# Sharing the low-part weight split between GPSIMD and the vector engine for the projection tiles of groups 1 to 7

A Trainium2 kernel in raw Bass, reviewed for correctness before it was run.

## The reference

~~~python
import math
import jax
import jax.numpy as jnp
from jax import lax
import numpy as np
D_MODEL = 2048
BATCH = 1
SEQ = 256
DEPTH = 1
HEAD_DIM = 128
D_MIX = D_MODEL
N_MIX_HEADS = D_MIX // HEAD_DIM
RET_HEADS = N_MIX_HEADS // 4
GDN_HEADS = (N_MIX_HEADS - RET_HEADS) // 2
MOBA_HEADS = N_MIX_HEADS - RET_HEADS - GDN_HEADS
RET_W = RET_HEADS * HEAD_DIM
GDN_W = GDN_HEADS * HEAD_DIM
MOBA_W = MOBA_HEADS * HEAD_DIM
IN_WIDTH = 4 * RET_W + 4 * GDN_W + 2 * GDN_HEADS + 4 * MOBA_W
RET_CHUNK = 128
GDN_CHUNK = 64
GDN_CONV = 4
MOBA_BLOCK = 256
MOBA_TOP_K = 3
MOBA_Q_BLOCK = 64
RMS_EPS = 1e-6
kernel_name = 'hymba_style_retention_gdn_moba_block'
def rms_norm(x, w):
    x32 = x.astype(jnp.float32)
    y = x32 * lax.rsqrt(jnp.mean(x32 * x32, axis=-1, keepdims=True) + RMS_EPS)
    return (y * w).astype(x.dtype)
def l2_norm(x):
    x32 = x.astype(jnp.float32)
    return (x32 * lax.rsqrt(jnp.sum(x32 * x32, axis=-1, keepdims=True) + RMS_EPS)).astype(x.dtype)
def to_heads(t, n_heads):
    b, s, _ = t.shape
    return t.reshape(b, s, n_heads, -1).transpose(0, 2, 1, 3)
def from_heads(t):
    b, h, s, d = t.shape
    return t.transpose(0, 2, 1, 3).reshape(b, s, h * d)
def causal_depthwise_conv(x, w):
    k, c = w.shape
    return lax.conv_general_dilated(x, w[:, None, :].astype(x.dtype), window_strides=(1,),
                                    padding=[(k - 1, 0)], dimension_numbers=('NWC', 'WIO', 'NWC'),
                                    feature_group_count=c)
def retention(q, k, v):
    in_dtype = v.dtype
    q, k, v = (t.astype(jnp.float32) for t in (q, k, v))
    b, h, s, d = q.shape
    c = RET_CHUNK
    n = s // c
    q = q.reshape(b, h, n, c, d)
    k = k.reshape(b, h, n, c, d)
    v = v.reshape(b, h, n, c, d)
    log_gamma = jnp.log1p(-jnp.exp2(-5.0 - jnp.arange(h, dtype=jnp.float32)))[:, None]
    pos = jnp.arange(c, dtype=jnp.float32)
    diff = pos[:, None] - pos[None, :]
    decay_mat = jnp.where(diff >= 0, jnp.exp(jnp.maximum(diff, 0.0) * log_gamma[:, :, None]), 0.0)
    scores = jnp.einsum('bhncd,bhnsd->bhncs', q, k) * decay_mat[None, :, None]
    intra = jnp.einsum('bhncs,bhnse->bhnce', scores, v)
    k_w = k * jnp.exp((c - 1 - pos) * log_gamma)[None, :, None, :, None]
    kv = jnp.einsum('bhncd,bhnce->nbhde', k_w, v)
    chunk_decay = jnp.exp(c * log_gamma)[:, :, None]
    def step(state, kv_n):
        return state * chunk_decay + kv_n, state
    _, s_prev = lax.scan(step, jnp.zeros((b, h, d, d), jnp.float32), kv)
    q_w = q * jnp.exp((pos + 1.0) * log_gamma)[None, :, None, :, None]
    cross = jnp.einsum('bhncd,nbhde->bhnce', q_w, s_prev)
    return (intra + cross).reshape(b, h, s, d).astype(in_dtype)
def gated_delta_rule(q, k, v, g, beta):
    in_dtype = v.dtype
    q, k, v, g, beta = (t.astype(jnp.float32) for t in (q, k, v, g, beta))
    b, h, s, d = q.shape
    c = GDN_CHUNK
    n = s // c
    q = q.reshape(b, h, n, c, d)
    k = k.reshape(b, h, n, c, d)
    v = v.reshape(b, h, n, c, d)
    g_cum = jnp.cumsum(g.reshape(b, h, n, c), axis=-1)
    beta = beta.reshape(b, h, n, c)
    causal = jnp.tril(jnp.ones((c, c), dtype=bool))
    strict = jnp.tril(jnp.ones((c, c), dtype=bool), -1)
    decay = jnp.exp(jnp.where(causal, g_cum[..., :, None] - g_cum[..., None, :], -jnp.inf))
    k_beta = k * beta[..., None]
    m = jnp.where(strict, jnp.einsum('bhncd,bhnsd->bhncs', k_beta, k) * decay, 0.0)
    rhs = jnp.concatenate([k_beta * jnp.exp(g_cum)[..., None], v * beta[..., None]], axis=-1)
    wu = lax.linalg.triangular_solve(m + jnp.eye(c, dtype=jnp.float32), rhs, left_side=True,
                                     lower=True, unit_diagonal=True)
    w, u = wu[..., :d], wu[..., d:]
    qk = jnp.einsum('bhncd,bhnsd->bhncs', q, k) * decay
    q_g = q * jnp.exp(g_cum)[..., None]
    g_last = g_cum[..., -1]
    k_g = k * jnp.exp(g_last[..., None] - g_cum)[..., None]
    def step(state, inp):
        q_n, k_n, w_n, u_n, qk_n, gl_n = inp
        v_new = u_n - jnp.einsum('bhcd,bhde->bhce', w_n, state)
        o = jnp.einsum('bhcd,bhde->bhce', q_n, state) + jnp.einsum('bhcs,bhse->bhce', qk_n, v_new)
        state = state * jnp.exp(gl_n)[..., None, None] + jnp.einsum('bhcd,bhce->bhde', k_n, v_new)
        return state, o
    xs = tuple(jnp.moveaxis(t, 2, 0) for t in (q_g, k_g, w, u, qk, g_last))
    _, o = lax.scan(step, jnp.zeros((b, h, d, d), jnp.float32), xs)
    return jnp.moveaxis(o, 0, 2).reshape(b, h, s, d).astype(in_dtype)
def moba_attention(q, k, v):
    b, h, s, d = q.shape
    n_blocks = -(-s // MOBA_BLOCK)
    s_pad = n_blocks * MOBA_BLOCK
    pad = ((0, 0), (0, 0), (0, s_pad - s), (0, 0))
    q, k, v = jnp.pad(q, pad), jnp.pad(k, pad), jnp.pad(v, pad)
    k_blocks = k.reshape(b, h, n_blocks, MOBA_BLOCK, d)
    v_blocks = v.reshape(b, h, n_blocks, MOBA_BLOCK, d)
    k_mean = jnp.mean(k_blocks.astype(jnp.float32), axis=3)
    k_sel = min(MOBA_TOP_K, n_blocks)
    scale = d ** -0.5
    slopes = jnp.exp2(-8.0 * jnp.arange(1, h + 1, dtype=jnp.float32) / h)
    bi = jnp.arange(b)[:, None, None, None]
    hi = jnp.arange(h)[None, :, None, None]
    blk_off = jnp.arange(MOBA_BLOCK)
    def one_query_block(i):
        start = i * MOBA_Q_BLOCK
        own = start // MOBA_BLOCK
        qc = lax.dynamic_slice_in_dim(q, start, MOBA_Q_BLOCK, axis=2)
        qpos = start + jnp.arange(MOBA_Q_BLOCK)
        gate = jnp.einsum('bhqd,bhnd->bhqn', qc.astype(jnp.float32), k_mean)
        gate = jnp.where(jnp.arange(n_blocks) < own, gate, -jnp.inf)
        gval, gidx = lax.top_k(gate, k_sel)
        sel_ok = jnp.isfinite(gval)
        k_g = k_blocks[bi, hi, gidx]
        kpos = gidx[..., None] * MOBA_BLOCK + blk_off
        dist_sel = (qpos[None, None, :, None, None] - kpos).astype(jnp.float32)
        s_sel = (jnp.einsum('bhqd,bhqjsd->bhqjs', qc, k_g).astype(jnp.float32) * scale
                 - slopes[None, :, None, None, None] * dist_sel)
        s_sel = jnp.where(sel_ok[..., None], s_sel, -jnp.inf)
        own_k = lax.dynamic_slice_in_dim(k, own * MOBA_BLOCK, MOBA_BLOCK, axis=2)
        own_v = lax.dynamic_slice_in_dim(v, own * MOBA_BLOCK, MOBA_BLOCK, axis=2)
        own_pos = own * MOBA_BLOCK + blk_off
        dist_own = (qpos[:, None] - own_pos[None, :]).astype(jnp.float32)
        s_own = (jnp.einsum('bhqd,bhsd->bhqs', qc, own_k).astype(jnp.float32) * scale
                 - slopes[:, None, None] * dist_own)
        s_own = jnp.where(own_pos[None, :] <= qpos[:, None], s_own, -jnp.inf)
        logits = jnp.concatenate([s_sel.reshape(b, h, MOBA_Q_BLOCK, k_sel * MOBA_BLOCK), s_own], axis=-1)
        p = jax.nn.softmax(logits, axis=-1)
        p_sel = p[..., :k_sel * MOBA_BLOCK].reshape(b, h, MOBA_Q_BLOCK, k_sel, MOBA_BLOCK)
        p_own = p[..., k_sel * MOBA_BLOCK:]
        v_g = v_blocks[bi, hi, gidx]
        o = jnp.einsum('bhqjs,bhqjsd->bhqd', p_sel, v_g) + jnp.einsum('bhqs,bhsd->bhqd', p_own, own_v)
        return o.astype(q.dtype)
    out = lax.map(one_query_block, jnp.arange(s_pad // MOBA_Q_BLOCK))
    out = jnp.moveaxis(out, 0, 2).reshape(b, h, s_pad, d)
    return out[:, :, :s]
def hybrid_layer(x, norm_w, w_in, conv_w, a_log, dt_bias, ret_norm_w, gdn_norm_w, q_norm_w, k_norm_w, w_out):
    h = rms_norm(x, norm_w)
    proj = jnp.einsum('btd,de->bte', h, w_in)
    sizes = (RET_W,) * 4 + (3 * GDN_W, GDN_W, GDN_HEADS, GDN_HEADS) + (MOBA_W,) * 4
    offsets = [int(o) for o in np.cumsum(sizes)[:-1]]
    rq, rk, rv, rg, gqkv, gz, ga, gb, mq, mk, mv, mz = jnp.split(proj, offsets, axis=-1)
    o_ret = retention(to_heads(rq, RET_HEADS), to_heads(rk, RET_HEADS) * HEAD_DIM ** -0.5,
                      to_heads(rv, RET_HEADS))
    y_ret = from_heads(rms_norm(o_ret, ret_norm_w[:, None, :])) * jax.nn.silu(rg)
    qkv = jax.nn.silu(causal_depthwise_conv(gqkv, conv_w))
    gq, gk, gv = jnp.split(qkv, 3, axis=-1)
    gq = l2_norm(to_heads(gq, GDN_HEADS)) * HEAD_DIM ** -0.5
    gk = l2_norm(to_heads(gk, GDN_HEADS))
    gv = to_heads(gv, GDN_HEADS)
    beta = jax.nn.sigmoid(gb.astype(jnp.float32)).transpose(0, 2, 1)
    g = (-jnp.exp(a_log.astype(jnp.float32))
         * jax.nn.softplus(ga.astype(jnp.float32) + dt_bias.astype(jnp.float32))).transpose(0, 2, 1)
    o_gdn = gated_delta_rule(gq, gk, gv, g, beta)
    y_gdn = from_heads(rms_norm(o_gdn, gdn_norm_w)) * jax.nn.silu(gz)
    mq = rms_norm(to_heads(mq, MOBA_HEADS), q_norm_w)
    mk = rms_norm(to_heads(mk, MOBA_HEADS), k_norm_w)
    o_moba = moba_attention(mq, mk, to_heads(mv, MOBA_HEADS))
    y_moba = from_heads(o_moba) * jax.nn.silu(mz)
    y = jnp.concatenate([y_ret, y_gdn, y_moba], axis=-1)
    return x + jnp.einsum('bte,ed->btd', y, w_out).astype(x.dtype)
def setup_inputs(seed: int = 0) -> dict:
    key = jax.random.key(seed)
    ks = jax.random.split(key, 12)
    f32 = jnp.float32
    x = jax.random.normal(ks[0], (BATCH, SEQ, D_MODEL), f32)
    norm_w = 1.0 + 0.02 * jax.random.normal(ks[1], (DEPTH, D_MODEL), f32)
    w_in = jax.random.normal(ks[2], (DEPTH, D_MODEL, IN_WIDTH), f32) * D_MODEL ** -0.5
    conv_w = jax.random.normal(ks[3], (DEPTH, GDN_CONV, 3 * GDN_W), f32) * GDN_CONV ** -0.5
    a_log = jnp.log(jax.random.uniform(ks[4], (DEPTH, GDN_HEADS), f32, minval=1.0, maxval=16.0))
    dt = jnp.exp(jax.random.uniform(ks[5], (DEPTH, GDN_HEADS), f32,
                                    minval=math.log(1e-3), maxval=math.log(0.1)))
    dt_bias = dt + jnp.log(-jnp.expm1(-dt))
    ret_norm_w = 1.0 + 0.02 * jax.random.normal(ks[6], (DEPTH, RET_HEADS, HEAD_DIM), f32)
    gdn_norm_w = 1.0 + 0.02 * jax.random.normal(ks[7], (DEPTH, HEAD_DIM), f32)
    q_norm_w = 1.0 + 0.02 * jax.random.normal(ks[8], (DEPTH, HEAD_DIM), f32)
    k_norm_w = 1.0 + 0.02 * jax.random.normal(ks[9], (DEPTH, HEAD_DIM), f32)
    w_out = jax.random.normal(ks[10], (DEPTH, D_MIX, D_MODEL), f32) * D_MIX ** -0.5
    return {'x': x, 'norm_w': norm_w, 'w_in': w_in, 'conv_w': conv_w, 'a_log': a_log,
            'dt_bias': dt_bias, 'ret_norm_w': ret_norm_w, 'gdn_norm_w': gdn_norm_w,
            'q_norm_w': q_norm_w, 'k_norm_w': k_norm_w, 'w_out': w_out}
def reference(x, norm_w, w_in, conv_w, a_log, dt_bias, ret_norm_w, gdn_norm_w, q_norm_w, k_norm_w, w_out):
    for layer in range(DEPTH):
        x = hybrid_layer(x, norm_w[layer], w_in[layer], conv_w[layer], a_log[layer], dt_bias[layer],
                         ret_norm_w[layer], gdn_norm_w[layer], q_norm_w[layer], k_norm_w[layer],
                         w_out[layer])
    return x
_drawn_inputs = setup_inputs
def setup_inputs(seed=0):
    import zlib
    import numpy as np
    out = dict(_drawn_inputs(seed))
    spreads = {}
    factors = {'norm_w': 3.392, 'ret_norm_w': 8.0, 'gdn_norm_w': 8.0, 'q_norm_w': 8.0, 'k_norm_w': 8.0}
    for name, (base, spread) in spreads.items():
        noise = np.random.default_rng([zlib.crc32(name.encode()), seed]).standard_normal(out[name].shape)
        drawn = base * np.exp(spread * noise) if base else spread * noise
        out[name] = jnp.asarray(drawn.astype(out[name].dtype))
    for name, factor in factors.items():
        out[name] = (out[name] * factor).astype(out[name].dtype)
    return out
~~~

## The kernel before

This version passed the check below.

Parts that the change does not touch are left out, as marked.

~~~python
from contextlib import ExitStack
import numpy as np
import concourse.bass as bass
from concourse import mybir
F32 = mybir.dt.float32
F32R = mybir.dt.float32r
ALU = mybir.AluOpType
ACT = mybir.ActivationFunctionType
AX = mybir.AxisListType
P = 128
D = 2048
T = 256
C = T // P
KC = D // P
RET, GDN, MOBA = 4, 6, 6
RET_COL = 0
GDN_COL = 4 * RET * P
AB_COL = GDN_COL + 4 * GDN * P
MOBA_COL = AB_COL + 2 * GDN
AB = 2 * GDN
EPS = 1e-6
SCALE = float(P) ** -0.5
CONV = 4
PAD = CONV - 1
TK = 2
TPH = KC // TK
UPT = 4 * TK
HEADS = RET + GDN + MOBA
GROUPS = HEADS + D // 512
NRAW, NSPLIT, LEAD = 8, 4, 3
TILES = GROUPS * TPH
PAIRS = [("gdn", 0), ("gdn", 1), ("gdn", 2), ("ret", 0), ("ret", 1), ("moba", 0), ("moba", 1), ("moba", 2)]
Y_BLOCK = {"ret": 0, "gdn": RET, "moba": RET + GDN}
POOL_LO = (0, 2)
LOW_AT = 4
LEVELS = 7
HALF = P // 2
HALVES = [(0, 0), (2, HALF), (1, 0), (3, HALF), (0, HALF), (2, 0), (1, HALF), (3, 0)]
K_ID, K_UP, K_ONE = 0, P, 2 * P
K_POW = 3 * P
K_FIRST = K_POW + 8
K_LEVEL = K_FIRST
K_DECAY = K_LEVEL + (LEVELS - 2) * HALF
K_DIST = K_DECAY + RET * P
K_FIRST_T = K_DIST + 3 * P
K_STACK = K_FIRST_T + HALF
K_KDEC = K_STACK + HALF
K_QDEC = K_KDEC + RET
K_COLS = K_QDEC + RET
R_NORM = 0
R_CONV = R_NORM + KC
R_RET = R_CONV + CONV * 3 * GDN
R_GDN = R_RET + RET
R_Q = R_GDN + 1
R_K = R_Q + 1
R_ROWS = R_K + 1
START = -14
U_GDN = {"gram": START, "ktr": 12, "vtok": 36, "t5": 60, "x6": 64, "y6": 68, "v0": 72, "s1": 77, "ks": 81, "v1": 86, "o": 91,
         "tr": 109}
for _l in range(1, LEVELS - 1):
    U_GDN[f"x{_l}"] = 12 * _l - 8
    U_GDN[f"y{_l}"] = 12 * _l - 4
U_FIRST = 100
LATE = 8
U_RET = {"gram": START + 2, "s1": -4, "qs": 4, "o": 4, "tr": 24}
U_MOBA = {"nrm": START + 2, "bc": 2, "score": 8, "pt": 26, "o": 34}
def constants():
    t = np.zeros((P, K_COLS), np.float64)
    p, c = np.arange(P)[:, None], np.arange(P)[None, :]
    t[:, K_ID:K_ID + P] = p == c
    t[:, K_UP:K_UP + P] = p <= c
    t[:, K_ONE:K_ONE + P] = 1
    c2 = np.arange(HALF)[None, :]
    for l in range(1, LEVELS - 1):
        b = 2 ** l
        t[:, K_LEVEL + (l - 1) * HALF:K_LEVEL + l * HALF] = ((p // b) % 2 == 1) & (c2 // b == p % HALF // b - 1)
    for h in range(RET):
        lg = np.log1p(-2.0 ** (-5.0 - h))
        t[:, K_DECAY + h * P:K_DECAY + (h + 1) * P] = np.where(c >= p, np.exp(np.maximum(c - p, 0) * lg), 0) * SCALE
        t[:, K_KDEC + h] = np.exp((P - 1 - np.arange(P)) * lg) * SCALE
        t[:, K_QDEC + h] = np.exp((np.arange(P) + 1) * lg)
    t[:, K_FIRST_T:K_FIRST_T + HALF] = np.where((c2 % 2 == 1) & (p % HALF == c2 - 1), -1, 0)
    t[:, K_STACK:K_STACK + HALF] = p % HALF == c2
    s = np.arange(2 * P)[None, :]
    t[:, K_DIST:K_DIST + P] = np.where(c <= p, c - p, -1e30)
    t[:, K_DIST + P:K_DIST + 3 * P] = np.where(s <= p + P, s - p - P, -1e30)
    t[:, K_POW:K_POW + 8] = -0.5
    return t.astype(np.float32)
def layer(nc, x, norm_w, w_in, conv_w, a_log, dt_bias, ret_norm_w, gdn_norm_w, q_norm_w, k_norm_w, w_out,
          table, out):
    ctx = ExitStack()
    with ctx:
        def sb(name, shape, dt=F32):
            return ctx.enter_context(nc.sbuf_tensor(name, shape, dt))
        sems = {}
        def S(name):
            if name not in sems:
                sems[name] = ctx.enter_context(nc.semaphore(name))
            return sems[name]
        w_raw = sb("w_raw", [P, NRAW, TK * 512])
        w_hi = sb("w_hi", [P, NSPLIT, TK * 512], F32R)
        w_lo = sb("w_lo", [P, NSPLIT, TK * 512], F32R)
        hT = sb("hT", [P, KC, 2, T], F32R)
        yT = sb("yT", [P, KC, 2, T], F32R)
        cst = sb("cst", [P, K_COLS])
        prow = sb("prow", [R_ROWS, P])
        pcol = sb("pcol", [P, R_ROWS])
        raw = sb("raw", [P, 2, 4, PAD + T])
        cv = sb("cv", [P, 2 * 3 * T])
        th = sb("th", [P, 2 * 3 * T])
        kq = sb("kq", [P, 2, C, 2, P])
        sq = sb("sq", [P, 2, C, 2, P])
        vT = sb("vT", [P, 2, T])
        zg = sb("zg", [P, 2, 2, T])
        dd = sb("dd", [P, 4, P])
        ee = sb("ee", [P, 4, P])
        er = sb("er", [P, 4, P])
        mT = sb("mT", [P, 4, P])
        aT = sb("aT", [P, 4, P])
        vr = sb("vr", [P, 4, P])
        ktok = sb("ktok", [P, 2, P])
        gm = sb("gm", [P, 4, HALF])
        gs = sb("gs", [P, 4, HALF])
        gt = sb("gt", [P, 4, P])
        xs = sb("xs", [P, 4, HALF])
        sq_o = sb("sq_o", [P, P])
        v0 = sb("v0", [P, 2, P])
        v0s = sb("v0s", [P, 2, P])
        v1 = sb("v1", [P, 2, P])
        st = sb("st", [P, 2, P])
        os_ = sb("os", [P, 2, C, P])
        on = sb("on", [P, 2, C, P])
        yf = sb("yf", [P, 2, T])
        ab = sb("ab", [P, 16, C, GDN])
        wab_hi = sb("wab_hi", [P, KC, AB], F32R)
        wab_lo = sb("wab_lo", [P, KC, AB], F32R)
        bias = sb("bias", [P, 2, GDN])
        sm = sb("sm", [P, 128])
        pj = [ctx.enter_context(nc.psum_tensor(f"pj{s}", [P, 512], F32)) for s in range(4)]
        mx_all = ctx.enter_context(nc.psum_tensor("mx", [P, 4, 512], F32))
# ... lines 141 to 165 left out
        def place(t, r):
            g, q = t // TPH, t % TPH
            if g == 0:
                return r // TK, q * TK + r % TK
            return q // 2, q % 2 * UPT + r
        def block_of(tile, g, s, r):
            if g == 0:
# ... lines 173 to 176 left out
        def lo_count(n, vec):
            v = sum(q < n for q in POOL_LO)
            return n - v if vec else v
        def wait_lo(eng, n):
            if n not in POOL_LO:
                eng.wait_ge(S("lo_vec"), lo_count(n + 1, True))
            else:
                eng.wait_ge(S("lo_pool"), lo_count(n + 1, False))
        def wait_used(eng, n):
            g, q = n // TPH, n % TPH
            if g == 0 and q < TPH - 1:
                eng.wait_ge(S("tile_used"), q + 1)
            elif g < HEADS and (g == 0 or q % 2):
                eng.wait_ge(S("proj_done"), 4 * g + q // 2 + 1)
            elif g < HEADS:
                eng.wait_ge(S("tile_used"), TPH - 1 + (g - 1) * TPH // 2 + q // 2 + 1)
            elif q < TPH - 1:
                eng.wait_ge(S("tile_used"), TPH - 1 + (HEADS - 1) * TPH // 2 + (TPH - 1) * (g - HEADS) + q + 1)
            else:
                eng.wait_ge(S("out_psum"), 2 * (g + 1 - HEADS))
        def finished(v):
# ... lines 198 to 200 left out
            if g == 0:
                return (0, (rest - 57) // 2) if rest >= 57 and rest % 2 else None
            return (g, rest // 16) if rest % 16 == 15 else None
        def conv_at(h, i):
            at = (3 * h + i) * T
            return cv[:, at:at + T]
        def low_part(eng, n, name):
            eng.wait_ge(S("hi_done"), n + 1)
            eng.tensor_tensor(w_lo[:, n % NSPLIT, :], w_raw[:, n % NRAW, :],
# ... lines 210 to 212 left out
        def _(sp):
# ... lines 214 to 216 left out
            def load(n):
                group, q = n // TPH, n % TPH
                rows = slice(q * TK * P, (q + 1) * TK * P)
                if n >= NRAW:
# ... lines 221 to 224 left out
                if group < HEADS:
                    kind, j = PAIRS[group // 2]
                    heads = {"gdn": GDN, "ret": RET, "moba": MOBA}[kind]
                    col = {"gdn": GDN_COL, "ret": RET_COL, "moba": MOBA_COL}[kind]
                    h = 2 * j + group % 2
                    if group == 0:
# ... lines 231 to 235 left out
                    else:
                        s = q // 2
                        rows = slice(q % 2 * UPT * P, (q % 2 + 1) * UPT * P)
                        src = w_in[0, rows, col + (s * heads + h) * P:col + (s * heads + h + 1) * P].rearrange("(k p) c -> p k c", p=P)
                        dst = w_raw[:, n % NRAW, :].rearrange("p (k c) -> p k c", k=UPT)
                        for k in range(0, UPT, UPT // TK):
                            sp.dma_start(dst[:, k:k + UPT // TK], src[:, k:k + UPT // TK]).then_inc(S(f"w_in{n % NRAW}"), 16)
                else:
                    g = group - HEADS
# ... lines 245 to 253 left out
            for n in range(TILES):
                load(n)
                group = n // TPH - 1 - HEADS
                if group >= 0 and n % TPH == 3:
                    load_x(2 * group)
                    load_x(2 * group + 1)
# ... lines 260 to 273 left out
        def _(act):
# ... lines 275 to 280 left out
            def raw_free(g, s):
                p, h = g // 2, g % 2
                if p == 0:
                    return
                kind, j = PAIRS[p - 1]
                if s == 3:
                    act.wait_ge(S("zg"), p)
                elif kind == "gdn":
                    act.wait_ge(S("conv_v" if s == 2 else "conv_kq"), 2 * j + h + 1)
                elif kind == "ret":
                    act.wait_ge(S("o_psum" if s == 0 else "r_vtok"), p if s == 0 else j + 1)
                else:
# ... lines 293 to 297 left out
            def first_tap(g, s):
                p, h = g // 2, g % 2
                j = PAIRS[p][1]
                act.wait_ge(S("evac"), 4 * g + s + 1)
                if j and s < 2:
                    act.wait_ge(S("silu_kq"), 4 * (j - 1) + 2 * h + 2)
                elif j:
# ... lines 305 to 307 left out
            def send(n):
                g, c = n // 2, n % 2
                act.wait_ge(S("out_ready"), n + 1)
                act.dma_start(out[0, c * P:(c + 1) * P, g * 512:(g + 1) * 512],
                              sq[:, n % 2].rearrange("p c k t -> p (c k t)")).then_inc(S(f"out_sent{n % 2}"), 16)
            pos = [0]
            def advance(u):
                for v in range(pos[0], min(u, 64 * GROUPS)):
                    if finished(v):
                        g, s = finished(v)
                        evacuate(g, s)
                        if 0 < g < GDN and s < 3:
                            first_tap(g, s)
                    if v % UPT == 0 and v // UPT + LEAD < TILES:
                        high_part(v // UPT + LEAD)
                    if v > 64 * HEADS and v % 64 == 0:
                        send(2 * (v // 64 - HEADS) - 2)
                        send(2 * (v // 64 - HEADS) - 1)
                pos[0] = max(pos[0], u)
            act.wait_ge(S("x0_in"), 16)
            act.activation(junk_a,
# ... lines 329 to 333 left out
            for k in range(KC):
# ... lines 335 to 337 left out
                if k == 1 or k == 3:
                    high_part(k // 2 + 1)
                if k % 2 and k >= 5:
                    advance(UPT * (k // 2 - 1))
            act.wait_ge(S("wab_in"), 16)
            act.activation(wab_hi[:, :, :], wab[:, :, :], ACT.Copy).then_inc(S("wab_hi_done"), 1)
# ... lines 344 to 386 left out
            def mix_gdn(p, j, base):
                U = {k: base + v for k, v in U_GDN.items()}
# ... lines 389 to 391 left out
                act.activation(th3[:, :, 2], cv3[:, :, 2], ACT.Tanh, scale=0.5).then_inc(S("tanh_v"), 1)
                advance(max(U["x1"], 128 * (p + 1) + 1))
                gate_tanh(p)
                advance(U["ktr"] + 2)
# ... lines 396 to 413 left out
                    act.activation(gt[a:a + HALF, :, a:a + HALF], gs[a:a + HALF, :, :], ACT.Copy).then_inc(S("gt_wide"), 1)
                if more:
                    decay_exp(j + 1)
                advance(U["v0"] + 1)
                act.wait_ge(S("v0s"), 2 * j + 2)
                for h in range(2):
                    act.activation(v0[:, h, :], mx[3][:, h * P:(h + 1) * P], ACT.Copy,
                                   scale=sm[:, 124 + 2 * h:125 + 2 * h]).then_inc(S("v0"), 1)
                advance(U["s1"] + 1)
                act.wait_ge(S("s1_psum"), j + 1)
                act.activation(st[:, :, :], mx[1][:, 0:2 * P].rearrange("p (h c) -> p h c", h=2), ACT.Copy).then_inc(S("st"), 1)
                advance(U["v1"])
                act.wait_ge(S("v1_psum"), j + 1)
                for h in range(2):
                    act.activation(v1[:, h, :], mx[1][:, (2 + h) * P:(3 + h) * P], ACT.Copy,
                                   scale=sm[:, 125 + 2 * h:126 + 2 * h]).then_inc(S("v1"), 1)
                advance(U["o"] + 1)
                act.wait_ge(S("o_psum"), p + 1)
                act.activation(os_[:, :, :, :], mx[2][:, :].rearrange("p (h c e) -> p h c e", h=2, c=C), ACT.Copy).then_inc(S("os"), 1)
                squares(p)
                if more:
                    square_first(j + 1)
                    advance(base + 103)
                    tanh_kq(j + 1, 1)
                    square_second(j + 1)
                advance(U["tr"] + 4)
                split_y(p, Y_BLOCK["gdn"] + 2 * j)
            def squares(p):
                act.wait_ge(S("os_full"), p + 1)
                for n in range(4):
                    act.wait_ge(S("os_sq"), 4 * p + n) if 4 * p + n else None
                    act.activation(sq_o[:, :], os_[:, n // 2, n % 2, :], ACT.Square,
                                   accum_out=sm[:, 48 + n:49 + n]).then_inc(S("os_sq"), 1)
            def mix_ret(p, j, base):
                U = {k: base + v for k, v in U_RET.items()}
                advance(U["gram"] + 2)
                act.wait_ge(S("r_vtok"), j + 1)
                act.activation(vr[:, :, :], four(mx[1][:, :]), ACT.Copy).then_inc(S("r_vr"), 1)
                for h in range(2):
                    act.activation(ktok[:, h, :], mx[2][:, h * P:(h + 1) * P], ACT.Copy,
                                   scale=cst[:, K_KDEC + 2 * j + h:K_KDEC + 2 * j + h + 1]).then_inc(S("r_ktok"), 1)
                advance(U["s1"])
                act.wait_ge(S("r_s1_psum"), j + 1)
                act.activation(st[:, :, :], mx[3][:, 0:2 * P].rearrange("p (h c) -> p h c", h=2), ACT.Copy).then_inc(S("r_st"), 1)
                advance(base + 1)
                gate_tanh(p)
                advance(U["o"] + 2)
                act.wait_ge(S("o_psum"), p + 1)
                act.activation(os_[:, :, :, :], mx[2][:, :].rearrange("p (h c e) -> p h c e", h=2, c=C), ACT.Copy).then_inc(S("os"), 1)
                squares(p)
                advance(U["tr"])
                split_y(p, Y_BLOCK["ret"] + 2 * j)
            def mix_moba(p, j, base):
                U = {k: base + v for k, v in U_MOBA.items()}
                lg = th[:, 0:6 * P].rearrange("p (h c) -> p h c", h=2)
                pr = th[:, 6 * P:12 * P].rearrange("p (h c) -> p h c", h=2)
                advance(U["nrm"])
                for h in range(2):
                    act.wait_ge(S("m_tr"), 2 * j + h + 1)
                    act.activation(sq[:, h].rearrange("p c k t -> p (c k t)"), mx[(3, 2)[h]][:, :], ACT.Square).then_inc(S("m_sq"), 1)
                act.wait_ge(S("m_vtok"), j + 1)
                act.activation(vr[:, :, :], four(mx[1][:, :]), ACT.Copy).then_inc(S("m_vr"), 1)
                advance(base + 1)
                gate_tanh(p)
                advance(U["score"])
                act.wait_ge(S("score"), j + 1)
                for h in range(2):
                    for c in range(C):
                        a, b = (0, P) if c == 0 else (P, 3 * P)
                        act.activation(lg[:, h, a:b], mx[(0, 3)[h]][:, a:b], ACT.Copy,
                                       scale=sm[:, 64 + 4 * h + c:65 + 4 * h + c]).then_inc(S("m_lg"), 1)
                for n in range(4):
                    h, c = n // 2, n % 2
                    a, b = (0, P) if c == 0 else (P, 3 * P)
                    act.wait_ge(S("m_max"), 4 * j + n + 1)
                    act.activation(pr[:, h, a:b], lg[:, h, a:b], ACT.Exp, bias=sm[:, 72 + n:73 + n],
                                   accum_out=sm[:, 76 + n:77 + n]).then_inc(S("m_exp"), 1)
                advance(U["pt"])
                act.wait_ge(S("pt_psum"), 2 * j + 1)
                act.activation(kq[:, 0].rearrange("p c k t -> p (c k t)")[:, 0:3 * P], mx[2][:, 0:3 * P], ACT.Copy).then_inc(S("pt_a"), 1)
                advance(U["o"])
                split_y(p, Y_BLOCK["moba"] + 2 * j)
            tanh_kq(0, 0)
            advance(U_FIRST + 4)
            decay_exp(0)
            square_first(0)
            tanh_kq(0, 1)
            square_second(0)
            for p, (kind, j) in enumerate(PAIRS):
                {"gdn": mix_gdn, "ret": mix_ret, "moba": mix_moba}[kind](p, j, 128 * (p + 1) + (LATE if p == 0 else 0))
            advance(64 * GROUPS)
            send(6)
            send(7)
            act.wait_ge(S("out_sent0"), 64)
            act.wait_ge(S("out_sent1"), 64)
        @block.gpsimd
        def _(pool):
            def power(dst, src, n):
                return pool.tensor_tensor(sm[:, dst:dst + n], sm[:, src:src + n], cst[:, K_POW:K_POW + n], ALU.pow)
            pool.memset(raw[:, :, :, 0:PAD], 0.0).then_inc(S("pad_zero"), 1)
            pool.memset(gt[:, :, :], 0.0).then_inc(S("wide_zero"), 1)
            pool.wait_ge(S("cst_in"), 16)
            pool.wait_ge(S("ms_done"), 1)
            power(6, 4, 2).then_inc(S("rstd_done"), 1)
            for n in POOL_LO:
                low_part(pool, n, "lo_pool")
            def split_y(p, y0):
                pool.wait_ge(S("y_hi"), p + 1)
                pool.tensor_tensor(yT[:, y0:y0 + 2, 1, :], yf[:, :, :], yT[:, y0:y0 + 2, 0, :].bitcast(F32),
                                   ALU.subtract).then_inc(S("y_lo"), 1)
            def rms_power(p):
                pool.wait_ge(S("o_ms"), p + 1)
                power(56, 52, 4).then_inc(S("o_pow"), 1)
            def mix_gdn(p, j):
                pool.wait_ge(S("g_nk"), j + 1)
                power(32, 24, 4).then_inc(S("g_pow"), 1)
                pool.wait_ge(S("g_norm"), j + 1)
                power(36, 28, 4).then_inc(S("g_pow"), 1)
                rms_power(p)
                split_y(p, Y_BLOCK["gdn"] + 2 * j)
            def mix_ret(p, j):
                rms_power(p)
                split_y(p, Y_BLOCK["ret"] + 2 * j)
            def mix_moba(p, j):
                pool.wait_ge(S("m_norm"), j + 1)
                power(64, 80, 8).then_inc(S("m_pow"), 1)
                split_y(p, Y_BLOCK["moba"] + 2 * j)
            for p, (kind, j) in enumerate(PAIRS):
                {"gdn": mix_gdn, "ret": mix_ret, "moba": mix_moba}[kind](p, j)
        @block.vector
        def _(dve):
            pos = [0]
            def residual(n):
                g, c = n // 2, n % 2
                dve.wait_ge(S("out_psum"), n + 1)
                dve.wait_ge(S(f"xr_in{n % 3}"), 16 * (n // 3 + 1))
                if n >= 2:
                    dve.wait_ge(S(f"out_sent{n % 2}"), 16 * (n // 2))
                dve.tensor_tensor(sq[:, n % 2].rearrange("p c k t -> p (c k t)"), pj[n % 4][:, :],
                                  cv[:, (n % 3) * 512:(n % 3 + 1) * 512], ALU.add).then_inc(S("out_ready"), 1)
            def advance(u):
                for v in range(pos[0], min(u, 64 * GROUPS)):
                    n = v // UPT + LEAD
                    if v % UPT == LOW_AT and n < TILES:
                        low_part(dve, n, "lo_vec")
                    if v > 64 * HEADS and v % 64 == 0:
                        residual(2 * (v // 64 - HEADS) - 2)
                        residual(2 * (v // 64 - HEADS) - 1)
                pos[0] = max(pos[0], u)
            for c in range(C):
                dve.wait_ge(S(f"x{c}_in"), 16)
                if c:
                    dve.wait_ge(S("ss_vec"), c)
                dve.scalar_tensor_tensor(junk_v, x_sb[:, c, 1024:], 1.0, x_sb[:, c, 1024:], ALU.mult, ALU.mult,
                                         accum_out=sm[:, 2 * c + 1:2 * c + 2]).then_inc(S("ss_vec"), 1)
            dve.wait_ge(S("ss_vec"), C)
            dve.wait_ge(S("ss_act"), C)
            halves = sm[:, 0:4].rearrange("p (c h) -> p c h", h=2)
            dve.tensor_tensor(sm[:, 8:10], halves[:, :, 0], halves[:, :, 1], ALU.add).then_inc(S("ss2"), 1)
            dve.wait_ge(S("ss2"), 1)
            dve.tensor_scalar(sm[:, 4:6], sm[:, 8:10], 1.0 / D, EPS, ALU.mult, ALU.add).then_inc(S("ms_done"), 1)
            dve.wait_ge(S("norm_psum"), 1)
            dve.tensor_copy(pcol[:, 0:KC], mx[3][:, 0:KC]).then_inc(S("norm_cols"), 1)
            dve.wait_ge(S("rstd_psum"), 1)
            dve.tensor_copy(rstd_row, mx[3][:, 0:T]).then_inc(S("rstd_row"), 1)
            dve.wait_ge(S("rstd_row"), 1)
            def norm_two(b):
                dve.wait_ge(S("hT_psum"), b + 1)
                if b >= 6:
                    dve.wait_ge(S("h_hi"), 2 * (b - 6) + 2)
                    dve.wait_ge(S("h_lo"), 2 * (b - 6) + 2)
                dve.tensor_tensor(h_tmp(2 * b, 2).rearrange("p (k t) -> p k t", k=2),
                                  (pj + mx)[b][:, :].rearrange("p (k t) -> p k t", k=2),
                                  rstd_row.unsqueeze(1).broadcast_to([P, 2, T]), ALU.mult).then_inc(S("h_tmp"), 1)
            norm_two(0)
            norm_two(1)
            for k in range(KC):
                dve.wait_ge(S("h_hi"), k + 1)
                dve.scalar_tensor_tensor(hT[:, k, 1, :], h_tmp(k), pcol[:, R_NORM + k:R_NORM + k + 1],
                                         hT[:, k, 0, :].bitcast(F32), ALU.mult, ALU.subtract).then_inc(S("h_lo"), 1)
                if k == 1:
                    low_part(dve, 1, "lo_vec")
                if k % 2 and k // 2 + 2 < KC // 2:
                    norm_two(k // 2 + 2)
                if k % 2:
                    advance(UPT * (k // 2))
            dve.wait_ge(S("wab_hi_done"), 1)
            dve.tensor_tensor(wab_lo[:, :, :], wab[:, :, :], wab_hi[:, :, :].bitcast(F32), ALU.subtract).then_inc(S("wab_lo_done"), 1)
            advance(66)
            conv_step = [0]
            th3, cv3 = (b[:, :].rearrange("p (h s t) -> p h s t", h=2, s=3) for b in (th, cv))
            def conv(j, h, s):
                dst = conv_at(h, {0: 1, 1: 0, 2: 2}[s])
                dve.wait_ge(S("tap"), 6 * j + 3 * h + s + 1)
                for k in range(1, CONV):
                    tap = pcol[:, R_CONV + k * 3 * GDN + s * GDN + 2 * j + h:][:, 0:1]
                    if k > 1:
                        conv_step[0] += 1
                        ins.then_inc(S("conv_step"), 1)
                        dve.wait_ge(S("conv_step"), conv_step[0])
                    ins = dve.scalar_tensor_tensor(dst, raw[:, h, s, k:k + T], tap, dst, ALU.mult, ALU.add)
                ins.then_inc(S(("conv_q", "conv_kq", "conv_v")[s]), 1)
            dve.wait_ge(S("params_psum"), 1)
            dve.tensor_copy(pcol[:, KC:], mx[2][:, KC:R_ROWS]).then_inc(S("param_cols"), 1)
            dve.wait_ge(S("param_cols"), 1)
            dve.wait_ge(S("cst_in"), 16)
            dve.wait_ge(S("cst_in2"), 16)
            for sec in range(3):
                conv(0, 0, sec)
            steps = [0]
            def link(ins):
                steps[0] += 1
                ins.then_inc(S("ab_step"), 1)
                dve.wait_ge(S("ab_step"), steps[0])
            def over_chunks(ap):
                return ap.unsqueeze(1).broadcast_to([P, C, GDN])
            dve.wait_ge(S("bias_in"), 2 * 16)
            dve.wait_ge(S("tanh_b"), 1)
            link(dve.tensor_tensor(ab[:, A_Z], mx[1][:, 0:2 * AB].rearrange("p (c h) -> p c h", c=C)[:, :, 0:GDN],
                                   over_chunks(bias[:, 1, :]), ALU.add))
            link(dve.tensor_scalar(ab[:, A_T1], ab[:, A_Z], -1.0, None, ALU.mult))
            dve.tensor_tensor(ab[:, A_T1], ab[:, A_Z], ab[:, A_T1], ALU.min).then_inc(S("negabs_z"), 1)
            dve.wait_ge(S("exp_z"), 1)
            dve.tensor_scalar(ab[:, A_U], ab[:, A_E], 1.0, None, ALU.add).then_inc(S("one_plus"), 1)
            dve.wait_ge(S("one_plus"), 1)
            link(dve.tensor_scalar(ab[:, A_T2], ab[:, A_U], 1.0, None, ALU.subtract))
            link(dve.tensor_tensor(ab[:, A_T2], ab[:, A_E], ab[:, A_T2], ALU.subtract))
            link(dve.reciprocal(ab[:, A_T3], ab[:, A_U]))
            link(dve.tensor_tensor(ab[:, A_T2], ab[:, A_T2], ab[:, A_T3], ALU.mult))
            dve.wait_ge(S("ln_u"), 1)
            link(dve.tensor_tensor(ab[:, A_T2], ab[:, A_T2], ab[:, A_L], ALU.add))
            link(dve.scalar_tensor_tensor(ab[:, A_T2], ab[:, A_Z], 0.0, ab[:, A_T2], ALU.max, ALU.add))
            dve.wait_ge(S("expa_done"), 1)
            link(dve.tensor_tensor(ab[:, A_T2], ab[:, A_T2], over_chunks(sm[:, 16:16 + GDN]), ALU.mult))
# ... lines 648 to 660 left out
            def gate(p):
                dve.wait_ge(S("tanh_z"), p + 1)
                dve.scalar_tensor_tensor(zg[:, p % 2, :, :], zg[:, p % 2, :, :], 1.0, raw[:, :, 3, PAD:], ALU.add, ALU.mult).then_inc(S("zg"), 1)
            def mean_square(p, gdn):
                dve.wait_ge(S("os_sq"), 4 * p + 4)
                if gdn:
                    dve.tensor_tensor(sm[:, 104:108], sm[:, 48:52], sm[:, 112:116], ALU.mult).then_inc(S("o_ms0"), 1)
                    dve.wait_ge(S("o_ms0"), p + 1)
                    dve.tensor_scalar(sm[:, 52:56], sm[:, 104:108], EPS, None, ALU.add).then_inc(S("o_ms"), 1)
                else:
                    dve.tensor_scalar(sm[:, 52:56], sm[:, 48:52], 1.0 / P, EPS, ALU.mult, ALU.add).then_inc(S("o_ms"), 1)
            def norm_out(p, gdn):
                dve.wait_ge(S("o_pow"), p + 1)
                if gdn:
                    dve.tensor_tensor(sm[:, 60:64], sm[:, 56:60], sm[:, 108:112], ALU.mult).then_inc(S("o_fac"), 1)
                else:
# ... lines 677 to 694 left out
            def mix_gdn(p, j, base):
                U = {k: base + v for k, v in U_GDN.items()}
# ... lines 697 to 735 left out
                for l in range(1, LEVELS):
# ... lines 737 to 741 left out
                    else:
                        dve.tensor_copy(two_banks(xs[HALF:P, :, :]), solve_psum(0)[HALF:P]).then_inc(S("xs"), 1)
                    if l == 2 and more:
                        conv(j + 1, 0, 0)
                    elif l == 5 and more:
                        conv(j + 1, 0, 2)
                    else:
# ... lines 749 to 816 left out
            def mix_ret(p, j, base):
                U = {k: base + v for k, v in U_RET.items()}
# ... lines 819 to 836 left out
            def mix_moba(p, j, base):
                U = {k: base + v for k, v in U_MOBA.items()}
# ... lines 839 to 852 left out
                for h in range(2):
# ... lines 854 to 858 left out
                    for c in range(C):
                        a, b = (0, P) if c == 0 else (P, 3 * P)
                        n = 2 * h + c
                        dve.tensor_reduce(sm[:, 72 + n:73 + n], lg[:, h, a:b], AX.X, ALU.max, negate=True).then_inc(S("m_max"), 1)
                for h in range(2):
                    dve.wait_ge(S("m_exp"), 4 * j + 2 * h + 2)
# ... lines 865 to 885 left out
            silu_kq(0, 1)
            for p, (kind, j) in enumerate(PAIRS):
                {"gdn": mix_gdn, "ret": mix_ret, "moba": mix_moba}[kind](p, j, 128 * (p + 1) + (LATE if p == 0 else 0))
            advance(64 * GROUPS)
            residual(6)
            residual(7)
        @block.tensor
        def _(pe):
            pos = [0]
            def unit(v):
                g, t = v // 64, v // UPT
                n, r = t, v % UPT
                if r == 0:
                    wait_lo(pe, n)
                if g < HEADS:
                    s, kc = place(t, r)
                    first, last = kc == 0, kc == KC - 1
                    if first and g < 2:
                        pe.wait_ge(S("h_tmp"), s + 1)
                    if first and g:
                        pe.wait_ge(S("evac"), 4 * (g - 1) + s + 1)
                    if g == 0 and s == 0:
                        pe.wait_ge(S("h_hi"), kc + 1)
                    high, low = (block_of(w[:, n % NSPLIT, :], g, s, r) for w in (w_hi, w_lo))
                    pe.matmul(pj[s][:, 0:T], high, hT[:, kc, 0, :], start=first, stop=False)
                    if g == 0 and s == 0:
                        pe.wait_ge(S("h_lo"), kc + 1)
                    pe.matmul(pj[s][:, 0:T], high, hT[:, kc, 1, :], start=False, stop=False)
# ... lines 914 to 916 left out
                else:
                    hi = w_hi[:, n % NSPLIT, :].rearrange("p (k c) -> p k c", k=TK)
                    lo = w_lo[:, n % NSPLIT, :].rearrange("p (k c) -> p k c", k=TK)
                    k, c, half = r // 4, r // 2 % 2, r % 2
                    kc = (t % TPH) * TK + k
                    first, last = kc == 0, kc == KC - 1
                    bank = pj[(2 * (g - HEADS) + c) % 4]
                    if first and half == 0:
                        if g < HEADS + 2:
                            pe.wait_ge(S("evac"), 4 * (HEADS - 1) + 2 * (g - HEADS) + c + 1)
                        else:
                            pe.wait_ge(S("out_ready"), 2 * (g - HEADS - 2) + c + 1)
                    if kc % 2 == 0 and half == 0 and c == 0 and g == HEADS:
                        block_ready(kc // 2)
                    tok = slice(c * P, (c + 1) * P)
                    if half == 0:
                        ins = pe.matmul(bank[:, :], yT[:, kc, 0, tok], hi[:, k, :], start=first, stop=False)
                    else:
                        pe.matmul(bank[:, :], yT[:, kc, 1, tok], hi[:, k, :], start=False, stop=False)
                        ins = pe.matmul(bank[:, :], yT[:, kc, 0, tok], lo[:, k, :], start=False, stop=last)
                        if last:
                            ins.then_inc(S("out_psum"), 1)
                if r == UPT - 1 and not last:
                    ins.then_inc(S("tile_used"), 1)
            def block_ready(b):
                order = {"ret": 3, "gdn": 0, "moba": 5}
                kind = "ret" if b < 2 else "gdn" if b < 5 else "moba"
                p = order[kind] + b - {"ret": 0, "gdn": 2, "moba": 5}[kind]
                pe.wait_ge(S("y_lo"), p + 1)
            def stream(u):
                for v in range(pos[0], min(u, 64 * GROUPS)):
                    unit(v)
                pos[0] = max(pos[0], u)
            def x_blocks(b, c):
                for k in range(2 * b, 2 * b + 2):
# ... lines 952 to 997 left out
            def mix_gdn(p, j, base):
                U = {k: base + v for k, v in U_GDN.items()}
# ... lines 1000 to 1016 left out
                for l in range(1, LEVELS):
# ... lines 1018 to 1048 left out
                    if l == 3:
# ... lines 1050 to 1055 left out
                        ins.then_inc(S("vtok"), 1)
                    if l == 4 and j + 1 < GDN // 2:
                        pe.wait_ge(S("g_norm"), j + 1)
                        decay_rows(j + 1)
# ... lines 1060 to 1104 left out
            def mix_ret(p, j, base):
                U = {k: base + v for k, v in U_RET.items()}
# ... lines 1107 to 1136 left out
            def mix_moba(p, j, base):
                U = {k: base + v for k, v in U_MOBA.items()}
# ... lines 1139 to 1179 left out
            decay_rows(0)
            for p, (kind, j) in enumerate(PAIRS):
                {"gdn": mix_gdn, "ret": mix_ret, "moba": mix_moba}[kind](p, j, 128 * (p + 1) + (LATE if p == 0 else 0))
            stream(64 * GROUPS)
_INS = ['x', 'norm_w', 'w_in', 'conv_w', 'a_log', 'dt_bias', 'ret_norm_w', 'gdn_norm_w', 'q_norm_w', 'k_norm_w',
        'w_out']
def kernel(**inputs):
# ... lines 1187 to 1192 left out
    for name in _INS:
        a = _np.ascontiguousarray(inputs[name])
        arrays[f"in_{name}_dram"] = a
        args.append(nc.dram_tensor(f"in_{name}_dram", a.shape, _mybir.dt.from_np(a.dtype), kind="ExternalInput").ap())
    arrays["table_dram"] = constants()
    args.append(nc.dram_tensor("table_dram", (P, K_COLS), F32, kind="ExternalInput").ap())
    args.append(nc.dram_tensor("out_0_dram", (1, T, D), F32, kind="ExternalOutput").ap())
# ... lines 1200 to 1203 left out
~~~

## The change

Each streamed weight tile is split into a rounded high part and a residual low part, and almost all of the residual subtractions run on the vector engine. The change hands every fourth tile from 9 to 61 to GPSIMD by extending `POOL_LO`. GPSIMD gets its own `advance`, which issues its tiles at fixed points of the unit schedule between the small power steps of the GDN pairs. The waits already derive their counts from `POOL_LO`, so consumers follow the new owner of each tile, and the vector engine should gain time during the mixing phases.

~~~diff
--- before.py
+++ after.py
@@ -30,9 +30,9 @@
 NRAW, NSPLIT, LEAD = 8, 4, 3
 TILES = GROUPS * TPH
 PAIRS = [("gdn", 0), ("gdn", 1), ("gdn", 2), ("ret", 0), ("ret", 1), ("moba", 0), ("moba", 1), ("moba", 2)]
 Y_BLOCK = {"ret": 0, "gdn": RET, "moba": RET + GDN}
-POOL_LO = (0, 2)
+POOL_LO = (0, 2) + tuple(range(TPH + 1, 8 * TPH, 4))
 LOW_AT = 4
 LEVELS = 7
 HALF = P // 2
 HALVES = [(0, 0), (2, HALF), (1, 0), (3, HALF), (0, HALF), (2, 0), (1, HALF), (3, 0)]
@@ -515,32 +515,44 @@
             pool.wait_ge(S("cst_in"), 16)
             pool.wait_ge(S("ms_done"), 1)
             power(6, 4, 2).then_inc(S("rstd_done"), 1)
             for n in POOL_LO:
-                low_part(pool, n, "lo_pool")
+                if n < LEAD:
+                    low_part(pool, n, "lo_pool")
+            pos = [0]
+            def advance(u):
+                for v in range(pos[0], u):
+                    n = v // UPT + LEAD
+                    if v % UPT == 0 and n in POOL_LO:
+                        low_part(pool, n, "lo_pool")
+                pos[0] = max(pos[0], u)
             def split_y(p, y0):
                 pool.wait_ge(S("y_hi"), p + 1)
                 pool.tensor_tensor(yT[:, y0:y0 + 2, 1, :], yf[:, :, :], yT[:, y0:y0 + 2, 0, :].bitcast(F32),
                                    ALU.subtract).then_inc(S("y_lo"), 1)
             def rms_power(p):
                 pool.wait_ge(S("o_ms"), p + 1)
                 power(56, 52, 4).then_inc(S("o_pow"), 1)
-            def mix_gdn(p, j):
+            def mix_gdn(p, j, base):
+                advance(base - 12)
                 pool.wait_ge(S("g_nk"), j + 1)
                 power(32, 24, 4).then_inc(S("g_pow"), 1)
+                advance(base + 30)
                 pool.wait_ge(S("g_norm"), j + 1)
                 power(36, 28, 4).then_inc(S("g_pow"), 1)
+                advance(base + 94)
                 rms_power(p)
+                advance(base + 110)
                 split_y(p, Y_BLOCK["gdn"] + 2 * j)
-            def mix_ret(p, j):
+            def mix_ret(p, j, base):
                 rms_power(p)
                 split_y(p, Y_BLOCK["ret"] + 2 * j)
-            def mix_moba(p, j):
+            def mix_moba(p, j, base):
                 pool.wait_ge(S("m_norm"), j + 1)
                 power(64, 80, 8).then_inc(S("m_pow"), 1)
                 split_y(p, Y_BLOCK["moba"] + 2 * j)
             for p, (kind, j) in enumerate(PAIRS):
-                {"gdn": mix_gdn, "ret": mix_ret, "moba": mix_moba}[kind](p, j)
+                {"gdn": mix_gdn, "ret": mix_ret, "moba": mix_moba}[kind](p, j, 128 * (p + 1) + (LATE if p == 0 else 0))
         @block.vector
         def _(dve):
             pos = [0]
             def residual(n):
~~~

## The check

The check is the build for the chip, then a run in the instruction-level simulator with its race detector on. The run must end, and the outputs must be finite and agree with the reference within bounds. The ways it can end:

A. it passes
B. a data race: two accesses to the same memory (SBUF, PSUM or DRAM) that nothing orders, a PSUM bank conflict among them
C. a semaphore race: a wait that different increments can meet, or an increment or clear that is not ordered with a wait and can change what the wait sees
D. deadlock or hang: instructions wait on each other for ever, whether the build finds the cycle, the simulator stops, or the run times out
E. NaN or inf turns up in an output or on the way
F. wrong values: finite, but they differ from the reference by more than the check allows
G. a read of memory that was never written or still holds another tile's data, or an access out of bounds
H. the build refuses the kernel: no space, an operand or instruction that the hardware rules do not allow, or a check of the builder such as low-precision accumulation
I. the chip stops the program with an error

## The review, before the run

**Ownership of `w_lo` (highest risk).** `POOL_LO` becomes 0, 2, 9, 13, ..., 61, which adds 14 tiles. GPSIMD issues tile n at `v = 8*(n-3)`, under `if v % UPT == 0 and n in POOL_LO`. The vector engine's `advance` is not in the diff. It still reads `if v % UPT == LOW_AT and n < TILES: low_part(dve, n, "lo_vec")`, with no test of `POOL_LO`. That was harmless before, because `advance` starts at tile `LEAD` = 3 and the pool tiles were 0 and 2. Now tile 9 is split twice.

Tile 9 on GPSIMD: `v = 48`, issued in `advance(base - 12)` = `advance(124)` for pair 0. Tile 9 on the vector engine: `v = 52`, issued in the norm loop at k = 15 through `advance(56)`. Both wait only for `hi_done >= 10`, and both write `w_lo[:, 1, :]`. Neither waits for `lo_vec` or `lo_pool`, and no other semaphore between them falls there: the first GDN handshake, `g_nk`, comes later on both engines. These are two unordered writes to the same SBUF bytes.

PE is exposed as well. For tile 9 `wait_lo` takes the pool branch, `lo_pool >= 3`. That wait does not cover the vector engine's duplicate write of the slot.

**Counts of `lo_vec`.** The waits use `lo_count(n + 1, True)`, which subtracts every pool tile. The vector engine still increments for all tiles except 0 and 2.
- Tile 8 waits for 7, and the seventh increment is tile 8, so this is correct.
- Tile 10 waits for 11 - 3 = 8, but the eighth increment is the vector engine's duplicate of tile 9. Tile 10's own write is the ninth.
- By tile 62 all 16 pool tiles are subtracted, so the wait is 47 while tile 62's own increment is number 61. The wait has slipped by 14.

For the vector engine's own tiles from tile 10 onward, this wait alone thus does not order PE's reads after the write. Any wait through `wait_lo` that protects `w_raw` reuse would be loose in the same way.

**Numerics.** Both duplicate writers compute the same subtraction from the same inputs. The high part runs about three tiles ahead, so the numbers may well come out right. The fault lies in ordering, and the race detector checks ordering.

**Semaphore shape.** `lo_vec` has only vector increments and `lo_pool` only GPSIMD ones. Each is monotone and in order on one engine, so this is no contest between different incrementers.

**Hang.** The excess `lo_vec` increments only release waits early. The GPSIMD order for pair 0 (base 136) is:
- tiles 9, 13, 17 before `g_nk`
- tile 21 before `g_norm`
- tiles 25 and 29 before `o_ms`
- tile 33 (v = 240) before `split_y`

ACT reaches `advance(U["tr"] + 4)` = 249 before its own `split_y`, so high part 33 precedes `y_hi`. Its squares come at `U["o"] + 1` = 228, after high part 29 at 208. Pairs 1 and 2 follow the same pattern. Tile 61 (v = 464) is issued by `advance(478)` in pair 2, so the retention and MoBA pairs have nothing left to issue. No cycle appears in the visible code; the hidden producers of `g_nk` and `g_norm` leave a little doubt.

**Slot reuse.** `high_part` is not shown. If it waits for tile n-4 to be consumed, as `wait_used` suggests, then `hi_done` also covers `w_lo` reuse for a single writer.

**Operands and space.** GPSIMD runs the same SBUF-only `tensor_tensor` it already ran for tiles 0 and 2. There is no PSUM operand, no new buffer and no new semaphore. The early loop keeps `if n < LEAD`, so tiles 0 and 2 are still issued once. The new `base` argument matches the other engines' expression.

**Least trusted place:** the vector engine's unfiltered `advance`, first at tile 9 in slot 1 of `w_lo`.

Chances: A 2%, B 89%, C 2%, D 3%, E 0.5%, F 2%, G 0.5%, H 0.5%, I 0.5%.

Forecast: B.

## The result

The version failed with a data race.

~~~text
RaceCondition: Single-core race (core 0)
WRITE(w_lo) without proper synchronization with prior op WRITE(w_lo) which is DVE instruction #38, but this WRITE is only synchronized with DVE instructions through #31.
Prior Instruction I-1776 : DVE TensorTensor wait:S[hi_done]>=10 out=[dt.float32r@w_lo_set+1024:[[4096, 128], [1, 1024]]] in=[dt.float32@w_raw_set+1024:[[8192, 128], [1, 1024]], dt.float32@w_hi_set+1024:[[4096, 128], [1, 1024]]] op=AluOpType.subtract  update:S[lo_vec]++1
Current Instruction I-1621 :  PL TensorTensor wait:S[hi_done]>=10 out=[dt.float32r@w_lo_set+1024:[[4096, 128], [1, 1024]]] in=[dt.float32@w_raw_set+1024:[[8192, 128], [1, 1024]], dt.float32@w_hi_set+1024:[[4096, 128], [1, 1024]]] op=AluOpType.subtract  update:S[lo_pool]++1
~~~

## The repair

A later version passed the same check. Against the failing version:

~~~diff
--- before.py
+++ after.py
@@ -560,19 +560,19 @@
                 dve.wait_ge(S("out_psum"), n + 1)
                 dve.wait_ge(S(f"xr_in{n % 3}"), 16 * (n // 3 + 1))
                 if n >= 2:
                     dve.wait_ge(S(f"out_sent{n % 2}"), 16 * (n // 2))
                 dve.tensor_tensor(sq[:, n % 2].rearrange("p c k t -> p (c k t)"), pj[n % 4][:, :],
                                   cv[:, (n % 3) * 512:(n % 3 + 1) * 512], ALU.add).then_inc(S("out_ready"), 1)
             def advance(u):
                 for v in range(pos[0], min(u, 64 * GROUPS)):
                     n = v // UPT + LEAD
-                    if v % UPT == LOW_AT and n < TILES:
+                    if v % UPT == LOW_AT and n < TILES and n not in POOL_LO:
                         low_part(dve, n, "lo_vec")
                     if v > 64 * HEADS and v % 64 == 0:
                         residual(2 * (v // 64 - HEADS) - 2)
                         residual(2 * (v // 64 - HEADS) - 1)
                 pos[0] = max(pos[0], u)
             for c in range(C):
                 dve.wait_ge(S(f"x{c}_in"), 16)
                 if c:
                     dve.wait_ge(S("ss_vec"), c)
~~~

## Why

**The fault.** The change gives tiles 9, 13, ..., 61 to GPSIMD by extending `POOL_LO`. It does not take them away from the vector engine. The vector engine's `advance` still reads `if v % UPT == LOW_AT and n < TILES:`, with no test of ownership.

Before the change this was harmless. The only GPSIMD tiles were 0 and 2, and `advance` starts at tile `LEAD` = 3. After it, 14 tiles are split by both engines.

**The instruction in the message.** Both instructions wait `hi_done>=10`, and `low_part` waits for `n + 1`, so n = 9. The offset 1024 in `w_lo` is slot 9 % 4 = 1, and the offset 1024 in `w_raw` is slot 9 % 8 = 1.

Counting the vector engine's compute instructions from one:
- 8 come before the `for k in range(KC)` loop: two sums of squares, `ss2`, `ms_done`, `norm_cols`, `rstd_row`, `norm_two(0)` and `norm_two(1)`.
- Up to the end of trip k = 15 there follow 16 `h_lo` instructions, 6 `norm_two` calls, tile 1, and tiles 3 to 9 from `advance`.

That makes 8 + 16 + 6 + 1 + 7 = 38. DVE #38 is therefore tile 9, issued in trip k = 15 by `advance(56)` at v = 52. By the same count #31 is `norm_two(7)` in trip k = 11.

**Why nothing orders the two.** GPSIMD issues its own tile 9 at v = 48 in `advance(base - 12)`, which is `advance(124)` for pair 0. Its wait is on `hi_done`, which ACT produces. That chain accounts for vector work only as far as ACT's waits reach it, directly or through another engine, and the tool puts this at #31. ACT's wait on `norm_two(7)` is the likely link, but that line is not printed.

Neither engine waits for the other's `lo_vec` or `lo_pool`. The duplicate at #38 and the GPSIMD write therefore have no order. The tool saw the vector write first and objected at the GPSIMD write.

**The second effect.** `lo_count(n + 1, True)` assumes that `lo_vec` skips every tile in `POOL_LO`. For tile 10 PE waits for 11 - 3 = 8. With the duplicate, the increments run 1, 3, 4, 5, 6, 7, 8, 9, 10, so the eighth belongs to tile 9 and this wait does not cover tile 10's own write. The excess grows to 14 by tile 62. The run stopped at the first race, so no message shows this one.

**The repair.** One condition changes: `and n not in POOL_LO`. It leaves each `w_lo` tile with one writer and removes the reported pair of writes. It also makes the increments agree with `lo_count` again: 1, 3, 4, 5, 6, 7, 8, 10, so the eighth is tile 10. This is a cure and does not merely silence the check, since the second access is gone and the waits count what they were written to count. The diff contains no other change, and the repaired version passed.

**Not settled.** It is not shown whether the failing version's numbers would have been right, or which of the later reads by PE would also have been reported.

## On a chip

It could do harm on a chip: the architecture page of the Trainium skill says that engines run in parallel and that unsynchronised access to the same memory is a real hazard. The two writes of tile 9 compute the same values as long as both run before their slots of `w_raw` and `w_hi` are refilled, so that pair alone may be harmless, but by the printed code the early `lo_vec` counts let PE read a `w_lo` slot before its residual is written. No chip run is shown.

## The review in hindsight

The review was right in both letter and place. The deciding step was to look beyond the diff at the vector engine's `advance` and ask what had kept it off GPSIMD tiles so far. The answer was only that it starts at `LEAD`, above 0 and 2.

It then placed both writes by number, v = 48 in `advance(124)` against v = 52 in `advance(56)`, and found no semaphore from one engine to the other. The tool named exactly this pair: tile 9, slot 1, `hi_done>=10`. Its arithmetic on `lo_vec` agrees with the code, though the run stopped before it could show that part. It also kept apart equal values and missing order, which steered it away from F.

## What to carry to other kernels

When work moves from one engine to another through a shared ownership list, check every loop that issues that work for a test against the list. A start index may have hidden the missing test while the list was short. Then recount the increments of the old owner's semaphore against the waits derived from the list, because duplicated work releases those waits early. Two engines that write identical values to one place still race if nothing orders them.
